# A change to a kernel

A Trainium2 kernel in Tile. Each change is traced through the code before it is run; then its result is given, and at the end why.

## The inputs

From the reference program:

~~~python
D_MODEL = 1024
BATCH = 1
SEQ = 2048
DEPTH = 1
DEC_BATCH = 1
DEC_SEQ = 256
PAST_LEN = 128
HEAD_DIM = 64
M_HEADS = 8
M_WIDTH = M_HEADS * HEAD_DIM
A_HEADS = 8
A_KV_HEADS = 2
A_WIDTH = A_HEADS * HEAD_DIM
KV_WIDTH = A_KV_HEADS * HEAD_DIM
MIX_WIDTH = M_WIDTH + A_WIDTH
N_GATES = 4 * M_HEADS
IN_COLS = 4 * M_WIDTH + N_GATES + A_WIDTH + 2 * KV_WIDTH
D_FF = 2816
CONV_W = 3
GRID_W = 64
CHUNK = 64
Q_BLOCK = 128
ROPE_THETA = 10000.0
EPS = 1e-6
kernel_name = "hybrid_mlstm_gqa_convffn_encoder"
_drawn_inputs = setup_inputs
def setup_inputs(seed: int = 0) -> dict:
    key = jax.random.key(seed)
    ks = jax.random.split(key, 20)
    nrm = jax.random.normal
    f32 = jnp.float32
    forget_bias = jnp.tile(jnp.linspace(3.0, 6.0, M_HEADS, dtype=f32), 2)
    b_gates = jnp.concatenate([
        0.1 * nrm(ks[0], (DEPTH, 2 * M_HEADS), f32),
        forget_bias[None] + 0.1 * nrm(ks[1], (DEPTH, 2 * M_HEADS), f32),
    ], axis=-1)
    conv_center = jnp.array([0.0, 1.0, 0.0], f32).reshape(1, 3, 1)
    return {
        "x_prompt": nrm(ks[2], (BATCH, SEQ, D_MODEL), f32),
        "x_sample": nrm(ks[3], (DEC_BATCH, DEC_SEQ, D_MODEL), f32),
        "w_in": nrm(ks[4], (DEPTH, D_MODEL, IN_COLS), f32) * D_MODEL ** -0.5,
        "b_gates": b_gates,
        "mh_norm_w": 1.0 + 0.05 * nrm(ks[5], (DEPTH, M_WIDTH), f32),
        "q_norm_w": 1.0 + 0.05 * nrm(ks[6], (DEPTH, HEAD_DIM), f32),
        "k_norm_w": 1.0 + 0.05 * nrm(ks[7], (DEPTH, HEAD_DIM), f32),
        "w_out": nrm(ks[8], (DEPTH, MIX_WIDTH, D_MODEL), f32) * MIX_WIDTH ** -0.5,
        "norm1_w": 1.0 + 0.05 * nrm(ks[9], (DEPTH, D_MODEL), f32),
        "norm2_w": 1.0 + 0.05 * nrm(ks[10], (DEPTH, D_MODEL), f32),
        "w_up": nrm(ks[11], (DEPTH, D_MODEL, 2 * D_FF), f32) * D_MODEL ** -0.5,
        "conv_w": conv_center + 0.3 * nrm(ks[12], (DEPTH, CONV_W, 2 * D_FF), f32),
        "conv_b": 0.01 * nrm(ks[13], (DEPTH, 2 * D_FF), f32),
        "w_down": nrm(ks[14], (DEPTH, D_FF, D_MODEL), f32) * D_FF ** -0.5,
        "final_norm_w": 1.0 + 0.05 * nrm(ks[15], (D_MODEL,), f32),
    }
def setup_inputs(seed=0):
    import zlib
    import numpy as np
    out = dict(_drawn_inputs(seed))
    spreads = {}
    factors = {'q_norm_w': 8.0, 'k_norm_w': 8.0, 'conv_b': 7.639, 'mh_norm_w': 3.215}
    for name, (base, spread) in spreads.items():
        noise = np.random.default_rng([zlib.crc32(name.encode()), seed]).standard_normal(out[name].shape)
        drawn = base * np.exp(spread * noise) if base else spread * noise
        out[name] = __import__('jax').numpy.asarray(drawn.astype(out[name].dtype))
    for name, factor in factors.items():
        out[name] = (out[name] * factor).astype(out[name].dtype)
    return out
~~~

## The kernel

This version passes the check below. Parts that the changes do not touch are left out, as marked.

~~~python
from contextlib import ExitStack
import numpy as np
import concourse.bass as bass
import concourse.tile as tile
from concourse import mybir
from concourse.masks import make_identity
F32 = mybir.dt.float32
F32R = mybir.dt.float32r
AF = mybir.ActivationFunctionType
ALU = mybir.AluOpType
AX = mybir.AxisListType
PSUM = bass.MemoryType.PSUM
DRAM = bass.MemoryType.DRAM
P = 128
D = 1024
NCC = D // P
T1, T2 = 2048, 256
T = T1 + T2
NT = T // P
NT1 = T1 // P
HD = 64
FF = 2816
NFC = FF // P
EPS = 1e-6
NEG = -1e30
ACOL = 2048
MPRI = 2000
STORE = "sync"
SCB = 2
MB = 2
MJ = 1
BLK = 768
BT = 256
NB = T // BT
NTB = 8
CX = 6
WU = {1: 2, 2: 4}
NX0 = 2
NPC = 1
WSTEP = 2
MXE = 2
LASTP = 3
OW3 = 3
OTB = 3
MXB = 8
LAGO = 2
AB = 3
NH = 386
NW = 2 * NH + 1
DT = (0, 2 * NH, 2 * NH + BLK, T)
APRI = 1000
WB = 8
RST = 512
QZB = 1
S1B = 2
DMB = 3
KWB = 2
CSTEPS = 52
ORDER = (0, 1, 2, 3, 4, 5, 8, 6, 7)
TDVE = 6
LEAD = 1.3
WD = 4
YB = 4
UB = 6
RW = 4
PO = 4
PB = 4
PEB = 2
XB = 4
PLAG = 3
ZT = 3
SG = 3
RS = 2
TP = 4
V, G = "vector", "gpsimd"
P1 = ((V, V),) * 7
LOP = ()
DLAG = 6
SEGS = ((0, NT1), (NT1, NT))
def f32(ap):
    return ap.bitcast(F32)
class Ctx:
    pass
def rstd_of(g, pool, ms, n, name):
    nc = g.nc
    r = pool.tile([P, n], F32, tag="rstd", name=name)
    nc.gpsimd.tensor_scalar(r, ms, EPS, None, ALU.add)
    nc.gpsimd.tensor_tensor(r, r, g.mhalf[:, 0:n], ALU.pow)
    return r
def split(g, hi, lo, src, r, col=None):
    nc = g.nc
    nc.sync.dma_start(r, src)
    nc.scalar.activation(hi, r, AF.Copy, scale=1.0 if col is None else col)
    if col is None:
        nc.vector.tensor_tensor(lo, r, f32(hi), ALU.subtract)
    else:
        nc.vector.scalar_tensor_tensor(lo, r, col, f32(hi), ALU.mult, ALU.subtract)
def load_split(g, hi, lo, src, pool, name, step, col=None, bufs=2):
    n = src.shape[-1]
    for k in range(0, n, step):
        r = pool.tile([P, step], F32, tag="raw", name=f"{name}_{k}", bufs=bufs)
        split(g, hi[:, k:k + step], lo[:, k:k + step], src[:, k:k + step], r, col)
def rstd_bc(g, sp, pp, sqs, n, ptag, name, bufs=1, act=False):
    nc = g.nc
    k = n // P
    ps = pp.tile([P, 512], F32, tag=ptag, name="rs_" + name, bufs=bufs)
    for t in range(k):
        for i, sq in enumerate(sqs):
            nc.tensor.matmul(ps[:, 504 + 2 * t:506 + 2 * t], sq[:, t * P:(t + 1) * P], g.ones, start=i == 0,
                             stop=i == len(sqs) - 1)
    r = sp.tile([P, 4], F32, tag="rcol", name="rcol_" + name)[:, 0:k]
    if act:
        sr = sp.tile([P, 4], F32, tag="rcol0", name="rcol0_" + name, bufs=1)[:, 0:k]
        nc.scalar.activation(sr, ps[:, 504:504 + 2 * k].rearrange("p (t o) -> p t o", o=2)[:, :, 0], AF.Sqrt, bias=g.eps)
    nc.vector.tensor_scalar(r, ps[:, 504:504 + 2 * k].rearrange("p (t o) -> p t o", o=2)[:, :, 0], EPS, None, ALU.add)
    if act:
        v, r = r, sr
        u = sp.tile([P, 4], F32, tag="rcol1", name="rcol1_" + name, bufs=1)[:, 0:k]
        nc.vector.reciprocal(r, r)
        nc.vector.scalar_tensor_tensor(u, r, -0.5, r, ALU.mult, ALU.mult)
        nc.vector.tensor_tensor(u, u, v, ALU.mult)
        nc.vector.scalar_tensor_tensor(r, u, 1.5, r, ALU.add, ALU.mult)
    else:
        nc.gpsimd.tensor_tensor(r, r, g.mhalf[:, 0:k], ALU.pow)
    for t in range(k):
        nc.tensor.matmul(ps[:, t * P:(t + 1) * P], r[:, t:t + 1].to_broadcast([P, P]), g.ident, start=True, stop=True)
    return ps[:, 0:n]
def phase_a(g, tc, sw, st_x, after_x, after_mm, after_pj):
    nc = g.nc
    with ExitStack() as st:
        sp = st.enter_context(tc.tile_pool(name="a_s", bufs=2, reuse_waits="tile"))
        cp = st.enter_context(tc.tile_pool(name="a_c", bufs=1, reuse_waits="tile"))
        pp = st.enter_context(tc.tile_pool(name="a_p", bufs=2, space=PSUM, reuse_waits="tile"))
        st_f = st.enter_context(ExitStack())
        wp = st_f.enter_context(tc.tile_pool(name="a_w", bufs=1, reuse_waits="tile"))
        sf = st_f.enter_context(tc.tile_pool(name="a_f", bufs=2, reuse_waits="tile"))
        st_j = st.enter_context(ExitStack())
        pj_ = st_j.enter_context(tc.tile_pool(name="a_j", bufs=2, space=PSUM, reuse_waits="tile"))
        sx = st_x.enter_context(tc.tile_pool(name="a_x", bufs=2, side="right", reuse_waits="tile"))
        pp.tile([P, 2, P], F32R, tag="pk", name="place_pk")
        pj_.tile([P, 1024], F32, tag="pj", name="place_pj", bufs=3)
        qkw = cp.tile([P, 2, HD], F32, name="qkw")
        rot = cp.tile([P, 2, HD], F32, name="rot")
        tab = cp.tile([P, NT1, 2, 2, HD], F32, name="tab")
        bgb = cp.tile([P, 32], F32, name="bgb")
        gps = [cp.tile([P, 2, 64], F32, name=f"gp{k}") for k in range(3)]
        ws = [wp.tile([P, 2, 800], F32R, name=f"w_a{c}") for c in range(NCC)]
        nTs, ms1 = {}, {}
        order = list(range(NT1, NT)) + list(range(NT1))
        first = [sw.tile([P, D], F32, tag="w", name=f"first{k}", bufs=WB) for k in range(8)]
        xw = [first[k].rearrange("p (c t) -> p c t", c=NCC) for k in range(NX0)]
        def front(i):
            b, o = i // 2, i % 2
            nT = nTs[i] = sf.tile([P, NCC, 2, P], F32R, tag="nT", name=f"n1T{i}", bufs=3)
            n = order.index(i)
            x = xw[n] if n < NX0 else sx.tile([P, NCC, P], F32, tag="x", name=f"x{i}", bufs=3)
            nc.sync.dma_start(x, g.xA[i])
            nc.scalar.activation(nT[:, :, 0, :], x, AF.Copy)
            nc.vector.tensor_tensor(nT[:, :, 1, :], x, f32(nT[:, :, 0, :]), ALU.subtract)
        def norm(i):
            b, o = i // 2, i % 2
            xr = sx.tile([P, D], F32, tag="xr", name=f"xr{i}", bufs=2)
            nc.sync.dma_start(xr, g.xR[i])
            g.st.dma_start(g.n1_d[b, :, :, o], f32(nTs[i]))
            z = sp.tile([P, 2], F32, tag="ms1", name=f"ms1_{i}", bufs=4)
            nc.scalar.activation(xr, xr, AF.Square, scale=1.0 / 32.0, accum_out=z[:, 0:1])
            nc.gpsimd.tensor_scalar(z[:, 0:1], z[:, 0:1], EPS, None, ALU.add)
            nc.gpsimd.tensor_scalar(z[:, 1:2], z[:, 0:1], EPS, None, ALU.mult)
            nc.gpsimd.tensor_tensor(g.rt[:, i:i + 1], z[:, 0:1], g.mhalf[:, 0:1], ALU.pow)
            ms1[i] = z
        def weights(cs):
            for c in cs:
                r = first[NX0 + c] if NX0 + c < 8 else sx.tile([P, D], F32, tag="x", name=f"ra{c}", bufs=3)
                split(g, ws[c][:, 0, :], ws[c][:, 1, :], g.w_a[c], r[:, 0:800], g.n1w[:, c:c + 1])
# ... lines 175 to 189 left out
        def tables2(n):
            eng = nc.vector if n.start < TDVE else nc.gpsimd
            for a in (1, 0):
                for r, t in enumerate((qkw, rot)):
                    eng.tensor_tensor(tab[:, n, a, r, :], tab[:, n, 0, r, :],
                                            t[:, a:a + 1, :].to_broadcast([P, n.stop - n.start, HD]), ALU.mult)
        def mm(*tiles):
            pjs = [pj_.tile([P, 1024], F32, tag="pj", name=f"pj{i}", bufs=3) for i in tiles]
# ... lines 198 to 209 left out
        def post1(i, pj):
            ri = g.rt[:, i:i + 1]
            u = pj[:, 0:640].rearrange("p (h d) -> p h d", d=HD)
            xh = sp.tile([P, 10, HD], F32, tag="xh", name=f"xh{i}", bufs=1)
            nc.scalar.activation(xh, u, AF.Square, scale=0.125)
            v = sp.tile([P, 2, 2, HD], F32R, tag="v", name=f"v{i}", bufs=2)
# ... lines 216 to 220 left out
            ms = sp.tile([P, 10], F32, tag="ms10", name=f"ms10_{i}")
            nc.vector.tensor_reduce(ms, xh, AX.X, ALU.add)
            r = sp.tile([P, 10], F32, tag="rstd", name=f"rqk{i}")
# ... lines 224 to 228 left out
            t1 = sp.tile([P, 10, HD], F32, tag="t1", name=f"t1_{i}")
            t2 = sp.tile([P, 10, HD], F32, tag="t2", name=f"t2_{i}", bufs=1)
# ... lines 231 to 235 left out
                    def half(t, z):
                        return t.rearrange("p h (r z f) -> p h r z f", r=2, z=2)[:, :, :, z, :]
# ... lines 238 to 242 left out
            qz = sp.tile([P, 8, P], F32R, tag="qz", name=f"qz{i}", bufs=2)
# ... lines 244 to 246 left out
            kz = sp.tile([P, 2, P], F32R, tag="kz", name=f"kz{i}", bufs=1)
# ... lines 248 to 250 left out
        def gates(i0, n):
            f = g.gtm[:, i0:i0 + n, 1, :]
            t4 = sp.tile([P, 4, 4, 16], F32, tag="t4", name=f"t4_{i0}", bufs=1)
# ... lines 254 to 264 left out
            for i in range(i0, i0 + n):
# ... lines 266 to 268 left out
                pg = pp.tile([40, 2, P], F32, tag="pk", name=f"pg{i}")
# ... lines 270 to 276 left out
        def post2(i, kz):
            pk = pp.tile([P, 2, P], F32R, tag="pk", name=f"pk{i}")
            kT = sp.tile([P, 2, P], F32R, tag="kT", name=f"kT{i}")
            for a in range(2):
                nc.tensor.transpose(pk[:, a, :], kz[:, a, :], g.identr)
            nc.scalar.activation(kT, f32(pk), AF.Copy)
            nc.scalar.dma_start(g.k_d[:, :, i * P:(i + 1) * P].rearrange("g p t -> p g t"), f32(kT))
# ... lines 284 to 320 left out
def gate_math(g, tc):
# ... lines 322 to 330 left out
    with ExitStack() as st:
        sp = st.enter_context(tc.tile_pool(name="g_s", bufs=1, side="right", reuse_waits="tile"))
        pp = st.enter_context(tc.tile_pool(name="g_p", bufs=1, space=PSUM, side="right", reuse_waits="tile"))
        def tmt(name):
            return sp.tile([P, NT, 2, 8], F32, name=name)
        def select(name, pattern, base, cm):
            t = sp.tile([P, P], F32, name=name)
            nc.gpsimd.memset(t, 1.0)
            nc.gpsimd.affine_select(out=t, in_=t, compare_op=ALU.is_ge, fill=0.0, base=base, pattern=pattern,
                                    channel_multiplier=cm)
            return t
# ... lines 342 to 344 left out
        lfc = sp.tile([P, 2, NT, 8], F32, name="lfc")
        nc.gpsimd.tensor_copy(lfc.rearrange("p b n h -> p n b h"), gt[:, :, 1])
        pb = pp.tile([P, 2, NT, 8], F32, tag="pb", name="pb")
# ... lines 348 to 356 left out
        mt = sp.tile([P, 2, NT, 8], F32, name="mt")
        for i0 in range(0, NT, 6):
            pt = pp.tile([P, 6, 64], F32, tag="pt", name=f"gpt{i0}")
# ... lines 360 to 363 left out
        nm = sp.tile([P, 2, NT, 8], F32, name="nm")
        nc.vector.tensor_tensor(nm, b.rearrange("p n b h -> p b n h"), mt, ALU.subtract)
        pe = []
        for d in range(2):
            pe.append(pp.tile([P, 2, NT, 8], F32, tag="pb" if d else "pt", name=f"pe{d}"))
# ... lines 369 to 372 left out
        mp, nml = sp.tile([P, 2, NT, 8], F32, name="mp"), sp.tile([P, 2, NT, 8], F32, name="nml")
# ... lines 374 to 379 left out
        def tok(k):
            return g.tm[:, :, k].rearrange("p n b h -> p b n h")
# ... lines 382 to 385 left out
        nc.scalar.activation(tok(3), mt, AF.Exp, scale=-1.0)
# ... lines 387 to 393 left out
        nmp = sp.tile([P, NT, 17], F32, name="nmp")
# ... lines 395 to 397 left out
        for i0 in range(0, NT, 4):
            n = min(4, NT - i0)
            pt = pp.tile([17, 4, P], F32, tag="pt", name=f"gnt{i0}")
            for i in range(i0, i0 + n):
                nc.tensor.transpose(pt[:, i - i0, :], nmp[:, i], g.ident)
            st_ = sp.tile([17, 4, P], F32, tag="nst", name=f"nst{i0}", bufs=2)
            nc.scalar.activation(st_[:, 0:n], pt[:, 0:n], AF.Copy)
            g.st.dma_start(g.nm_d[i0:i0 + n].rearrange("n r l -> r n l"), st_[:, 0:n])
def attention(g, tc, s1, s2, pp):
    nc = g.nc
    sp = s1
# ... lines 409 to 415 left out
    def load_kv(grp, k0, k1, after=None):
# ... lines 417 to 419 left out
        sp = s2 if n == NT1 else s1
        kv[(grp, k0)] = parts = []
        for t0 in range(0, n, 4):
            m = min(4, n - t0)
            s = f"{n}_{t0}"
            kk = sp.tile([P, m * P], F32R, tag="kk" + s, name=f"kk{grp}_{s}", bufs=1)
            kl1 = sp.tile([65, m * P], F32R, tag="kl1" + s, name=f"kl1{grp}_{s}", bufs=1)
            vv = sp.tile([P, m, P], F32R, tag="vv" + s, name=f"vv{grp}_{s}", bufs=1)
            vl = sp.tile([P, m, HD], F32R, tag="vl" + s, name=f"vl{grp}_{s}", bufs=1)
# ... lines 429 to 442 left out
    def part(s):
        t, r = 0, []
        for q in s.qs:
            r.append((t, q))
            t += q[2] - q[1]
        return r
    qzs = {}
    def load_q(n):
        if n in qzs or n >= len(hbs):
            return
        t = 0
        qz = qzs[n] = sp.tile([P, 4, P], F32R, tag="qz", name=f"bq{n}", bufs=QZB)
        for h, q0, q1 in hbs[n][1]:
            nc.sync.dma_start(f32(qz[:, t:t + q1 - q0]), g.q_d[h, q0:q1].rearrange("n p d -> p n d"))
            t += q1 - q0
    def prep(n):
# ... lines 459 to 469 left out
        pq = pp.tile([P, 1024], F32R, tag="sc", name="pq" + s.nm)
# ... lines 471 to 473 left out
        s.qq = sp.tile([P, 512], F32R, tag="qq", name="qq" + s.nm, bufs=2)
        nc.scalar.activation(s.qq[:, 0:s.N], f32(pq[:, 0:s.N]), AF.Copy)
        s.qm = sp.tile([65, 512], F32R, tag="qm", name="qm" + s.nm, bufs=2)
        nc.scalar.activation(s.qm[0:HD, 0:s.N], f32(pq[0:HD, 0:s.N]), AF.Copy)
        s.mx = sp.tile([P, 4, 2], F32, tag="mx", name="mx" + s.nm, bufs=2)
# ... lines 479 to 482 left out
    def maxstep(s):
        t0, z0 = s.todo.pop(0)
        ps = pp.tile([P, 1024], F32, tag="sc", name=f"px{s.nm}_{t0}_{z0}")
# ... lines 486 to 497 left out
    def prep2(s):
        nq = s.nq
        s.m4 = sp.tile([P, 4], F32, tag="m4", name="m4" + s.nm, bufs=2)
        nc.vector.tensor_reduce(s.m4[:, 0:nq], s.mx[:, 0:nq, 0:s.nsp], AX.X, ALU.max)
        m4r = sp.tile([P, 4], F32R, tag="m4r", name="m4r" + s.nm, bufs=2)
        nc.vector.tensor_scalar(m4r[:, 0:nq], s.m4[:, 0:nq], -1.0, None, ALU.mult)
        pr = pp.tile([P, 1024], F32, tag="sc", name="pr" + s.nm)
        for t in range(nq):
            nc.tensor.matmul(pr[:, t * P:(t + 1) * P], m4r[:, t:t + 1].to_broadcast([P, P]), g.identr, start=True,
                             stop=True)
        nc.scalar.activation(s.qm[HD:HD + 1, 0:s.N], pr[HD:HD + 1, 0:s.N], AF.Copy)
    def scores(s, kp):
        kk, kl1 = s.kv[kp // 2][0:2]
        ps = pp.tile([P, 1024], F32, tag="sc", name=f"ps{s.nm}_{kp}")
# ... lines 512 to 516 left out
        pe = sp.tile([P, 1024], F32, tag="pe", name=f"pe{s.nm}_{kp}", bufs=PEB)
        x = sp.tile([P, 2, 1024], F32R, tag="px", name=f"xx{s.nm}_{kp}", bufs=XB)
# ... lines 519 to 522 left out
    def values(s, kp, x):
        if kp == 0:
            s.pv = pp.tile([P, 512], F32, tag="pv", name="pv" + s.nm, bufs=1)
        vv, vl = s.kv[kp // 2][2:4]
        for z in range(2):
            kt = 2 * kp + z
            x1, x2 = (x[:, a, z * 512:(z + 1) * 512] for a in range(2))
            nc.tensor.matmul(s.pv, vv[:, kt % 4, :], x1, start=kt == 0, stop=False)
            nc.tensor.matmul(s.pv[0:HD], vl[:, kt % 4, :], x1, start=False, stop=False)
            nc.tensor.matmul(s.pv, vv[:, kt % 4, :], x2, start=False, stop=kt == s.nk - 1)
    def fin1(s):
        s.o1 = sp.tile([P, 256], F32, tag="o1", name="o1" + s.nm, bufs=1)
        if s.n == len(hbs) - 3:
            g.hold = s.o1
        s.rs = sp.tile([P, 256], F32, tag="rs", name="rs" + s.nm, bufs=1)
        for z in range(2):
            for r, o in ((0, s.o1), (HD, s.rs)):
                nc.scalar.activation(o[HD * z:HD * z + HD], s.pv[r:r + HD, 256 * z:256 * z + 256], AF.Copy)
# ... lines 541 to 563 left out
    def drain():
        b, kp, x = pend.pop(0)
        values(b, kp, x)
        if kp == b.nk // 2 - 1:
            fin1(b)
            fins.append(b)
# ... lines 570 to 574 left out
        for kp in range(nkp):
# ... lines 576 to 597 left out
def mlstm(g, tc, s1, sp, sw, sn, pj_, pm):
    nc = g.nc
    mhw = s1.tile([P, 4], F32, tag="mhw", name="mhw", bufs=1)
# ... lines 601 to 605 left out
    def weights(p):
        s = Pair()
        s.p = p
        s.hs = slice(2 * p, 2 * p + 2)
        s.w = [sw.tile([P, 2, 512], F32R, tag="w", name=f"wm{p}_{c}", bufs=WB) for c in range(NCC)]
        for c in range(NCC):
            load_split(g, s.w[c][:, 0, :], s.w[c][:, 1, :], g.w_m[p, c], g.raw, f"rm{p}_{c}", RST,
                       g.n1w[:, c:c + 1])
        s.kT, s.qb, s.va, s.C, s.kw = [], [], [], [], {}
        for i in range(NT):
            s.C.append(sp.tile([P, 2, 65], F32, tag="C", name=f"C{p}_{i}", bufs=NT))
        for b in range(NB):
            s.kT.append(s1.tile([P, BT], F32, tag="kT", name=f"mkT{p}_{b}", bufs=NB))
            s.qb.append(s1.tile([P, 2, 2, P], F32, tag="qb", name=f"qb{p}_{b}", bufs=NB))
            s.va.append(s1.tile([P, 2, 2, 65], F32, tag="va", name=f"va{p}_{b}", bufs=NB))
        return s
    def steps():
        for c in range(NCC):
            for o in range(2):
                for k, ah in enumerate(((0, 0), (0, 1), (1, 0))):
                    yield c, o, k, ah
    def proj(s, b):
        nm = f"{s.p}_{b}"
        nT = [sn.tile([P, 2, 2, P], F32R, tag="nT", name=f"mn{nm}_{c}", bufs=NTB) for c in range(NCC)]
        for c in range(NCC):
            nc.sync.dma_start(f32(nT[c]), g.n1_d[b, :, c])
        pj = pj_.tile([P, 2, BT], F32, tag="mj", name="mj" + nm, bufs=MJ)
# ... lines 633 to 640 left out
        og = s1.tile([P, 2, P], F32, tag="og", name="og" + nm, bufs=1)
        pv = pj_.tile([P, 2, BT], F32, tag="mj", name="mv" + nm, bufs=MJ)
# ... lines 643 to 652 left out
    def proj_halves(s, b, w0, name):
        nm = f"{s.p}_{b}"
        nT = [sn.tile([P, 2, 2, P], F32R, tag="nT", name=f"{name}n{nm}_{c}", bufs=NTB) for c in range(NCC)]
        for c in range(NCC):
            nc.sync.dma_start(f32(nT[c]), g.n1_d[b, :, c])
        pj = pj_.tile([P, 2, BT], F32, tag="mj", name=name + nm, bufs=MJ)
        for c, o, k, (a, h) in steps():
            nc.tensor.matmul(pj[:, o].rearrange("p (n t) -> p n t", t=P), s.w[c][:, a, w0 + o * P:w0 + (o + 1) * P], nT[c][:, :, h, :],
                             start=(c + o + k == 0), stop=(c == NCC - 1 and k == 2 and o == 1))
        return pj
    def proj_kv(s, b):
        pj = proj_halves(s, b, 0, "mj")
        nc.scalar.activation(s.kT[b], pj[:, 0], AF.Copy)
        s.vT = s1.tile([P, BT], F32, tag="og", name=f"vT{s.p}_{b}", bufs=1)
        nc.scalar.activation(s.vT, pj[:, 1], AF.Copy)
    def vback(s, b):
        pt = pm.tile([P, 2, P], F32, tag="m", name=f"mvt{s.p}_{b}")
        for o in range(2):
            nc.tensor.transpose(pt[:, o], s.vT[:, o * P:(o + 1) * P], g.ident)
        for o in range(2):
            nc.scalar.activation(s.va[b][:, o, :, 0:64], pt[:, o].rearrange("p (h d) -> p h d", h=2), AF.Copy,
                                 scale=g.rt[:, 2 * b + o:2 * b + o + 1])
        nc.gpsimd.memset(s.va[b][:, :, :, 64:65], 1.0)
    def proj_qo(s, b):
# ... lines 677 to 681 left out
        og = s.og[b] = s1.tile([P, BT], F32, tag="ogT", name=f"ogT{s.p}_{b}", bufs=OTB)
        rb = s1.tile([P, 2, P], F32, tag="og", name=f"rb{b}", bufs=1)
        nc.sync.dma_start(rb, g.nm_d[2 * b:2 * b + 2, 16].unsqueeze(0).to_broadcast([P, 2, P]))
        nc.vector.tensor_tensor(og, pj[:, 1], rb.rearrange("p n t -> p (n t)"), ALU.mult)
        nc.scalar.activation(og, og, AF.Tanh, scale=0.5)
        w = mhw[:, s.p:s.p + 1]
        nc.vector.tensor_scalar(og, og, w, w, ALU.mult, ALU.add)
    def projT(s, b):
        nm = f"{s.p}_{b}"
        pt = pm.tile([P, 2, P], F32, tag="m", name="mt" + nm)
        for o in range(2):
            nc.tensor.transpose(pt[:, o], s.kT[b][:, o * P:(o + 1) * P], g.ident)
        kt = s1.tile([P, 2, P], F32, tag="kt", name="mkt" + nm, bufs=1)
        nc.scalar.activation(kt, pt, AF.Copy)
        for o in range(2):
            i = 2 * b + o
            kw = s.kw[i] = s1.tile([P, 2, 2, 64], F32, tag="kw", name=f"kw{s.p}_{i}", bufs=KWB)
# ... lines 699 to 701 left out
    def upd(s, i):
        nm = f"{s.p}_{i}"
        kw = s.kw.pop(i)
        pu = pm.tile([P, 2, 130], F32, tag="m", name="mu" + nm)
# ... lines 706 to 714 left out
    def recur(s):
        for (c0, c1) in SEGS:
            for k in range(c1 - c0 - 1):
                for d in range(2):
                    c = c0 + k if d == 0 else c1 - 1 - k
                    nx = c + 1 if d == 0 else c - 1
                    nc.vector.scalar_tensor_tensor(s.C[nx][:, d, :], s.C[c][:, d, :], g.dec[:, s.p, d, c:c + 1],
                                                   s.C[nx][:, d, :], ALU.mult, ALU.add)
    def out_a(s, i):
        nm = f"{s.p}_{i}"
        o = Pair()
        o.dm = sp.tile([P, 2, 2, P], F32, tag="dm", name="dm" + nm, bufs=DMB)
# ... lines 727 to 735 left out
        if s.p < LASTP:
            if i % 2 == 0:
                s.og = s1.tile([P, 2, P], F32, tag="ogT", name="ogr" + nm, bufs=OTB)
# ... lines 739 to 741 left out
    def out_b(s, i, o):
        nm = f"{s.p}_{i}"
        pS = pm.tile([P, 2, P], F32, tag="m", name="mS" + nm)
# ... lines 745 to 750 left out
        pI = pm.tile([P, 2, 2, 65], F32, tag="m", name="mI" + nm)
# ... lines 752 to 754 left out
        o.s1 = sp.tile([P, 2, 2, 65], F32, tag="s1", name="s1" + nm, bufs=S1B)
        nc.vector.tensor_tensor(o.s1, pI.rearrange("p h d e -> p d h e"),
                                tm[:, i, 2, :, s.hs].unsqueeze(3).to_broadcast([P, 2, 2, 65]), ALU.mult)
    def out_c(s, i, o):
        nm = f"{s.p}_{i}"
        s1 = o.s1
        pN = pm.tile([P, 2, 2, 65], F32, tag="m", name="mN" + nm)
# ... lines 762 to 765 left out
        dn = sp.tile([P, 2, 2], F32, tag="dn", name="dn" + nm, bufs=4)
# ... lines 767 to 771 left out
        hh = o.hh = sp.tile([P, 2, 64], F32, tag="hh", name="hh" + nm, bufs=DLAG)
        nc.vector.tensor_tensor(hh, s1[:, 0, :, 0:64], s1[:, 1, :, 0:64], ALU.add)
        ms = sp.tile([P, 2], F32, tag="mms", name="mms" + nm, bufs=4)
# ... lines 775 to 780 left out
    def out_d(s, b, os2):
        nm = f"{s.p}_{b}"
        pT = pm.tile([P, 2, P], F32, tag="m", name="mT" + nm)
        for k, o in enumerate(os2):
            nc.tensor.transpose(pT[:, k], o.hh.rearrange("p h d -> p (h d)"), g.ident)
        mx = sp.tile([P, 2, P], F32, tag="mmx", name="mmx" + nm, bufs=1)
        if s.p < LASTP:
            nc.scalar.activation(mx, pT, AF.Copy, scale=mhw[:, s.p:s.p + 1])
        else:
            nc.vector.tensor_tensor(mx.rearrange("p n t -> p (n t)"), pT.rearrange("p n t -> p (n t)"), s.og[b], ALU.mult)
        (nc.scalar if s.p < LASTP else nc.sync).dma_start(g.mix_d[b, :, s.p], mx.rearrange("p n t -> p (n t)"))
# ... lines 792 to 843 left out
def phase_c(g, sn, sp, pp, wps):
# ... lines 845 to 847 left out
    def weights(c):
        wo.append([wps[c // 4].tile([P, 2, 512], F32R, tag="w", name=f"wo{c}_{k}", bufs=WB) for k in range(2)])
        for k, w in enumerate(wo[c]):
            t = g.raw.tile([P, 512], F32, tag="raw", name=f"ro{c}_{k}", bufs=2)
            split(g, w[:, 0, :], w[:, 1, :], g.w_out[0, c * P:c * P + P, 512 * k:512 * k + 512], t)
    def mix(b, c):
        if ORDER.index(b) % 2:
            m = sp.tile([P, 2, BT], F32R, tag="mx", name=f"cmx{b}_{c}", bufs=MXB)
        else:
            m = sn.tile([P, 2, BT], F32R, tag="nT", name=f"cmx{b}_{c}", bufs=NTB)
        if (b, c) == (ORDER[6], 0):
            nc.gpsimd.tensor_copy(m[0:1, 1, 0:1], g.hold[0:1, 0:1])
        nc.sync.dma_start(f32(m[:, 1]), g.mix_d[b, :, c])
        nc.scalar.activation(m[:, 0], f32(m[:, 1]), AF.Copy)
        nc.vector.tensor_tensor(m[:, 1], f32(m[:, 1]), f32(m[:, 0]), ALU.subtract)
        return m
    def loads(b):
        return [mix(b, c) for c in range(NCC - 1)]
    def loads2(b, mx):
        mx.append(mix(b, NCC - 1))
        i = ORDER.index(b)
        if i == NB - 1:
            x = [f32(sp.tile([P, 2, BT], F32R, tag="mx", name=f"cx{b}_{z}", bufs=MXB)) for z in range(4)]
        else:
            x = [sp.tile([P, 2, BT], F32, tag="x", name=f"cx{b}_{z}", bufs=CX) for z in range(2 if i == NB - 3 else 4)]
            x += [g.raw.tile([P, 512], F32, tag="raw", name=f"cx{b}_{z}", bufs=2).rearrange("p (o t) -> p o t", o=2)
                  for z in range(len(x), 4)]
        for z in range(4):
            nc.sync.dma_start(x[z], g.xT[b, :, 2 * z:2 * z + 2])
        return x
    def mm(b, zs, mx):
        pos = [pp.tile([P, 2, BT], F32, tag="po", name=f"po{b}_{z}") for z in zs]
        for cs in ((range(NCC),) if len(zs) == 1 else (range(NCC - 1), (NCC - 1,))):
            for po, z in zip(pos, zs):
                for o in range(2):
                    n = slice(((2 * z + o) % 4) * P, ((2 * z + o) % 4 + 1) * P)
                    for c in cs:
                        for k, (a, h) in enumerate(((0, 0), (0, 1), (1, 0))):
                            nc.tensor.matmul(po[:, o], wo[c][z // 2][:, a, n], mx[c][:, h, :],
                                             start=c + o + k == 0, stop=c == NCC - 1 and o == 1 and k == 2)
                    if o == 0 and len(zs) == 1:
                        yield None
        return pos
    def post(b, z, x, po, acc):
        nc.vector.tensor_tensor(x[z], po, x[z], ALU.add)
        g.st.dma_start(g.x1_d[b, :, 2 * z:2 * z + 2], x[z])
        q = acc if z == 0 else sp.tile([P, 2, BT], F32, tag="sq", name=f"csq{b}_{z}", bufs=1)
        nc.scalar.activation(q, x[z], AF.Square, scale=1.0 / 32.0)
        if z == 3 and b == ORDER[-1]:
            g.last_sq = q
        elif z:
            nc.vector.tensor_tensor(acc, acc, q, ALU.add)
    def tail(b, x, acc):
        if b == ORDER[-1]:
            sqs = [acc[:, 0], acc[:, 1], g.last_sq[:, 0], g.last_sq[:, 1]]
        else:
            nc.vector.tensor_tensor(acc[:, 0], acc[:, 0], acc[:, 1], ALU.add)
            sqs = [acc[:, 0]]
        r = rstd_bc(g, sp, pp, sqs, BT, "r", f"c{b}", act=b == ORDER[-1])
        for z in range(4):
            for o in range(2):
                nc.vector.scalar_tensor_tensor(x[z][:, o], x[z][:, o], g.n2w[:, 2 * z + o:2 * z + o + 1],
                                               r, ALU.mult, ALU.mult)
            (nc.gpsimd if b == ORDER[-1] else g.st).dma_start(g.n2_d[:, 2 * z:2 * z + 2, b * BT:(b + 1) * BT], x[z])
        g.normed.add(b)
# ... lines 913 to 918 left out
    for i, b in enumerate(ORDER):
        yield 2 * b
        mx = pre.pop(b) if b in pre else loads(b)
        x = loads2(b, mx)
        if i + 1 < NB and i + 1 != 6 and 2 * ORDER[i + 1] in g.mixed5:
            pre[ORDER[i + 1]] = loads(ORDER[i + 1])
        for zs in ((0, 1), (2,), (3,)) if i == NB - 2 else ((0,), (1,), (2,), (3,)):
            pos = yield from mm(b, zs, mx)
            if zs[0] == 0:
                if prev is not None:
                    tail(*prev)
                acc = sp.tile([P, 2, BT], F32, tag="acc", name=f"cacc{b}", bufs=1)
            for z, po in zip(zs, pos):
                post(b, z, x, po, acc)
            if zs[-1] < 3:
                yield None
        prev = (b, x, acc)
    g.c_end = lambda: tail(*prev)
OPS = ("11", "21", "t2", "t1", "t3", "22", "t4")
EARLY, MID, LATE = OPS[:3], OPS[3:4], OPS[4:]
ND = T // BLK
NG = NFC // 2
SMB = 4
ACB = 2
SQB = 4
WSD = ("t2", "t1", "t3", "22")
DOPS = ("11", "21", "22", "t1", "t3", "t2", "t4")
def n2_ops(pool, b, which):
    return {k: pool.tile([P, NCC // 2, 2, NH], F32R, tag="n" + k, name=f"n{k}_{b}", bufs=1) for k in which}
# ... lines 948 to 961 left out
SUMS = {"t1": (0, 0), "t3": (0, 1), "t4": (1, 0), "t2": (1, 1)}
def n2_sums(g, pool, b, c, engs=("vector",) * 4):
    nc = g.nc
    n = (DT[b + 1] - DT[b]) // 2
    rs = []
    for k in range(2):
        r = pool.tile([P, D], F32, tag="raw", name=f"rn{b}_{c}_{k}", bufs=RW)[:, 0:2 * n].rearrange("p (h t) -> p h t", h=2)
        nc.sync.dma_start(r, g.n2_d[:, c + NCC // 2 * k, DT[b]:DT[b + 1]].rearrange("p (h t) -> p h t", h=2))
        rs.append(r)
    (b11, b12), (b21, b22) = ((r[:, 0], r[:, 1]) for r in rs)
    for eng, (o, p, q) in zip(engs, ((b11, b12, b11), (b12, b22, b12), (b22, b22, b11), (b21, b21, b22))):
        getattr(nc, eng).tensor_tensor(o, p, q, ALU.subtract)
    for k in range(2):
        g.st.dma_start(g.n2t_d[b, k, :, c, :, 0:n], rs[k])
def w_sums(g, sa, a11, a12, a21, a22, dst, nm):
    nc = g.nc
    h = D // 2
    x, y = (sa.tile([P, D], F32, tag="sum", name=f"tw{k}_{nm}", bufs=SMB) for k in range(2))
    t2, t1, t3, t4 = x[:, 0:h], x[:, h:D], y[:, 0:h], y[:, h:D]
    for o, p, q, op in ((t1, a21, a22, ALU.add), (t2, t1, a11, ALU.subtract),
                        (t3, a11, a21, ALU.subtract), (t4, a12, t2, ALU.subtract)):
        nc.vector.tensor_tensor(o, p, q, op)
    for k, t in enumerate((x, y)):
        g.st.dma_start(dst[:, 2 * k:2 * k + 2], t.rearrange("p (k n) -> p k n", k=2))
    return x, y
def split_w(g, pool, src, nm):
    nc = g.nc
    m = src.shape[-1] // (D // 2)
    w = pool.tile([P, m, 2, NCC // 2, P], F32R, tag=f"w{m}", name="w" + nm, bufs=WU[m])
    hi, lo = (w[:, :, a].rearrange("p m c n -> p m (c n)") for a in range(2))
    src = src.rearrange("p (m n) -> p m n", m=m)
    nc.scalar.activation(hi, src, AF.Copy)
    nc.vector.tensor_tensor(lo, src, f32(hi), ALU.subtract)
    return [w[:, i] for i in range(m)]
class UpPair:
    def __init__(s, g, s1, ps, b, jj):
        s.g, s.nc, s.s1, s.ps, s.pc, s.b, s.jj = g, g.nc, s1, ps, ps, b, jj
        s.n = (DT[b + 1] - DT[b]) // 2
        s.nm = f"{b}_{jj}"
        r1 = s.raw(1)
        s.nc.sync.dma_start(r1, g.w_up[jj].rearrange("p c n -> p (c n)"))
        s.r1 = r1
        s.w = dict(zip(("11", "21"), split_w(g, s1, r1, "a" + s.nm)))
        s.p1 = s.bank("a")
    def raw(s, k, n=D):
        return s.s1.tile([P, D], F32, tag="raw", name=f"ru{k}_{s.nm}", bufs=RW)[:, 0:n]
    def bank(s, k):
        return (s.pc if k == "c" else s.ps).tile([P, 512], F32, tag="p", name=f"p{k}_{s.nm}", bufs=PB)[:, 0:s.n]
    def mul(s, p, k, ops, add=False):
        w = s.w.pop(k)
        for c in range(NCC // 2):
            for i, (aa, bb) in enumerate(((0, 0), (0, 1), (1, 0))):
                s.nc.tensor.matmul(p, w[:, aa, c, :], ops[k][:, c, bb, 0:s.n], start=c == 0 and i == 0 and not add,
                                   stop=c == NCC // 2 - 1 and i == 2, skip_group_check=add)
    def copy(s, o, p):
        s.nc.scalar.activation(o, p, AF.Copy)
    def add(s, o, p, q):
        s.nc.vector.tensor_tensor(o, p, q, ALU.add)
    def sums(s, sa):
        g, h, nc = s.g, D // 2, s.nc
        dst = g.wsu_d[s.jj // 2]
        if s.b:
            s.x, s.y = (sa.tile([P, D], F32, tag="sum", name=f"rs{k}_{s.nm}", bufs=SMB) for k in range(2))
# ... lines 1025 to 1059 left out
    def second(s, ops):
        s.p2 = s.bank("b")
        s.mul(s.p2, "21", ops)
def n2_block(g, sl, b):
    ops = {}
    for k, e in zip(OPS, P1):
        ops.update(n2_ops(sl[k], b, [k]))
        n2_load(g, ops, b, k, engs=e)
    return ops
def phase_d(g, tc, s1, sm, sw, pd, ops, first):
    nc = g.nc
    with ExitStack() as st:
        sr = st.enter_context(tc.tile_pool(name="d_l", bufs=1, side="right", reuse_waits="tile"))
        sl = {k: s1 if k in EARLY else sm if k in MID else sr for k in OPS}
        pp = st.enter_context(tc.tile_pool(name="d_p", bufs=2, space=PSUM, reuse_waits="tile"))
        with g.su as su:
            up_phase(g, tc, su, s1, sw, sl, (pd, pp), ops, first)
        down_phase(g, tc, st, s1, sl, (pp, pd))
def up_phase(g, tc, st, s1, sw, sl, banks, ops, first):
    nc = g.nc
    sa = st.enter_context(tc.tile_pool(name="d_a", bufs=1, reuse_waits="tile"))
    sp = st.enter_context(tc.tile_pool(name="d_s", bufs=2, reuse_waits="tile"))
# ... lines 1082 to 1087 left out
    cw = sa.tile([P, 4, 2 * NFC], F32, name="cw")
    nc.sync.dma_start(cw, g.conv)
    NC = NW - BLK
    carry = sa.tile([P, 2 * NFC, NC], F32, name="carry")
    H = BLK // 2
    def begin(b, gi):
        if (b, gi) == (0, 0):
            return first
        prs = [UpPair(g, s1, banks[k], b, 2 * gi + NFC * (1 - k)) for k in range(2)]
        for p in prs:
            p.mul(p.p1, "11", opsb[b])
        for p in prs:
            p.second(opsb[b])
        return prs
    def rest(b, gi, prs):
        if (b, gi) != (0, 0):
            for p in prs:
                p.sums(sw)
        o = NC if b else 1
        nn = DT[b + 1] - DT[b]
        us = [[sp.tile([P, NW], F32, tag="u", name=f"u{b}_{p.jj + k}", bufs=UB) for k in range(2)] for p in prs]
        for k in range(6):
            for p, u in zip(prs, us):
                p.step(k, opsb[b], sa, *(x[:, o:o + nn] for x in u))
        return us
    def conv(b, jj, u, y):
        if b:
            nc.scalar.activation(u[:, 0:NC], carry[:, jj, :], AF.Copy)
        if b < ND - 1:
            nc.scalar.activation(carry[:, jj, :], u[:, BLK:NW], AF.Copy)
        nc.scalar.activation(y, u[:, 1:1 + BLK], AF.Identity, scale=cw[:, 1, jj:jj + 1], bias=cw[:, 3, jj:jj + 1])
        cut = T1 - b * BLK
        if cut < BLK:
            yc = sp.tile([P, 2], F32, tag="yc", name=f"yc{b}_{jj}", bufs=2)
# ... lines 1122 to 1125 left out
        if cut < BLK:
            for t, k in ((cut - 1, 0), (cut, 2)):
                nc.scalar.activation(y[:, t:t + 1], u[:, t + k:t + k + 1], AF.Identity,
                                     scale=cw[:, k, jj:jj + 1], bias=yc[:, t - cut + 1:t - cut + 2])
    def gate(b, gi, us):
        yg, ya = (sa.tile([P, 2, 2, H], F32, tag="y", name=f"y{k}{b}_{gi}", bufs=YB) for k in "ga")
        for y, u, jj in ((yg, us[0], 2 * gi + NFC), (ya, us[1], 2 * gi)):
            for k in range(2):
                conv(b, jj + k, u[k], y[:, k].rearrange("p z n -> p (z n)"))
# ... lines 1135 to 1137 left out
        for k, src in (("11", ya[:, 0, 0]), ("21", ya[:, 1, 0]), ("22", ya[:, 1, 1])):
            g.st.dma_start(g.act_d[b, DOPS.index(k), :, gi], src)
        ts = sa.tile([P, 4, H], F32, tag="ts", name=f"ts{b}_{gi}", bufs=1)
        nc.vector.tensor_tensor(ts[:, 0:2], ya[:, :, 1], ya[:, 0], ALU.subtract)
        nc.vector.tensor_tensor(ts[:, 2], ya[:, 1, 1], ts[:, 0], ALU.subtract)
        nc.vector.tensor_tensor(ts[:, 3], ya[:, 1, 0], ts[:, 2], ALU.subtract)
        g.st.dma_start(g.act_d[b, 3:7, :, gi].rearrange("k p n -> p k n"), ts)
    opsb = {0: ops}
    seq = [(b, gi) for b in range(ND) for gi in range(NG)]
    prs = begin(0, 0)
    for i, (b, gi) in enumerate(seq):
        if b < ND - 1 and SG <= gi < SG + NCC // 2:
            n2_sums(g, s1, b + 1, gi - SG)
        k = (gi - 1) // 2 + (0 if b == 1 else NG // 2)
        if b and gi % 2 and k < NG or (b, gi) == (2, NG - 1):
            k = NG - 1 if gi == NG - 1 else k
            r = [s1.tile([P, D], F32, tag="raw", name=f"rd{k}_{z}", bufs=RW) for z in range(2)]
            for z in range(2):
                nc.sync.dma_start(r[z], g.w_down[0, (2 * k + z) * P:(2 * k + z + 1) * P, :])
            h = D // 2
            w_sums(g, sw, r[0][:, 0:h], r[1][:, 0:h], r[0][:, h:D], r[1][:, h:D],
                   g.wsd_d[:, :, k].rearrange("k p n -> p k n"), f"d{k}")
        us = rest(b, gi, prs)
        if i + 1 < len(seq):
            nb, ng = seq[i + 1]
            if nb not in opsb:
                opsb[nb] = n2_block(g, sl, nb)
            prs = begin(nb, ng)
        gate(b, gi, us)
def down_phase(g, tc, st, s1, sl, banks):
    nc = g.nc
    sp = st.enter_context(tc.tile_pool(name="e_s", bufs=2, reuse_waits="tile"))
    KB = BLK // BT
    H = BLK // 2
    hd = D // 2
    Z = (slice(0, H), slice(H, BLK))
    turn = [0]
    def act_tile(b, k, g0, g1):
        key = OPS[turn[0] % len(OPS)]
        t = n2_ops(sl[key], ND + turn[0], [key])[key]
        turn[0] += 1
        src = g.act_d[b, DOPS.index(k)]
        for z in range(0, g1 - g0, 2):
            m = min(2, g1 - g0 - z)
            hi, lo = (t[:, z:z + m, a, 0:H] for a in range(2))
            nc.sync.dma_start(f32(lo), src[:, g0 + z:g0 + z + m])
            nc.scalar.activation(hi, f32(lo), AF.Copy)
            nc.vector.tensor_tensor(lo, f32(lo), f32(hi), ALU.subtract)
        return t
    def wts(b, k, g0, g1):
        r = s1.tile([P, 2, hd], F32, tag="raw", name=f"re{b}_{k}_{g0}", bufs=RW)[:, 0:g1 - g0]
        if k in WSD:
            nc.sync.dma_start(r, g.wsd_d[WSD.index(k), :, g0:g1])
        else:
            c0, j0 = {"11": (0, 0), "21": (0, 1), "t4": (hd, 1)}[k]
            src = g.w_down[0].rearrange("(q two p) n -> two p q n", two=2, p=P)
            nc.sync.dma_start(r, src[j0, :, g0:g1, c0:c0 + hd])
        return split_w(g, s1 if g1 - g0 == 2 else sp, r.rearrange("p m n -> p (m n)"), f"e{b}_{k}_{g0}")
    def square(accs, b, c, z, sms, end):
        a = accs[c][:, Z[z]]
        first = not sms
        q = sp.tile([P, H], F32, tag=f"sm{z}" if first else "sq", name=f"sq{b}_{c}_{z}", bufs=1 if first else SQB)
        nc.scalar.activation(q, a, AF.Square, scale=1.0 / 32.0)
        if first or end and c == NCC - 1:
            sms.append(q)
        else:
            (nc.vector if end else nc.gpsimd).tensor_tensor(sms[0], sms[0], q, ALU.add)
        if not end:
            nc.scalar.activation(a, a, AF.Copy, scale=g.fw[:, c:c + 1])
    def finish(accs, b, z, sms, bank):
        r = rstd_bc(g, sp, bank, sms, H, "p", f"d{b}_{z}", bufs=4)
        def out(c):
            a = accs[c][:, Z[z]]
            if (b, z) == (ND - 1, 0) and c >= HALF:
                nc.vector.scalar_tensor_tensor(a, a, g.fw[:, c:c + 1], r, ALU.mult, ALU.mult)
            else:
                nc.vector.tensor_tensor(a, a, r, ALU.mult)
            g.st.dma_start(g.yT[c, :, b * BLK + z * H:b * BLK + (z + 1) * H], a)
        for c in range(NCC):
            out(c)
    HALF = NCC // 2
    for b in range(ND):
        accs = []
        for c in range(NCC):
            a = sp.tile([P, KB, BT], F32, tag=f"acc{c}", name=f"acc{b}_{c}", bufs=ACB)
# ... lines 1223 to 1226 left out
        def newbanks(pool, nm):
            return [pool.tile([P, 512], F32, tag="p", name=f"p{nm}{b}_{c}", bufs=4)[:, 0:H] for c in range(HALF)]
        def add(ps, c0, z, fin):
            for c in range(HALF):
                a = accs[c0 + c][:, Z[z]]
                nc.vector.tensor_tensor(a, ps[c], a, ALU.add)
                if fin:
                    square(accs, b, c0 + c, z, sms[z], b == ND - 1 and c0 == HALF and z == 0)
        def mul(ps, k, more):
            for g0, g1 in ((0, 4), (4, 8), (8, NG)):
                t = act_tile(b, k, g0, g1)
                ws = [(z, wts(b, k, z, min(z + 2, g1))) for z in range(g0, g1, 2)]
                steps = [(z + i, w[i], c) for z, w in ws for i in range(len(w)) for c in range(HALF)]
                if (b, k, g1) == (ND - 1, "t4", NG):
                    steps.sort(key=lambda v: v[2])
                for gi, w, c in steps:
                    for m, (aa, bb) in enumerate(((0, 0), (0, 1), (1, 0))):
                        nc.tensor.matmul(ps[c], w[:, aa, c, :], t[:, gi - g0, bb, 0:H],
                                         start=gi == 0 and m == 0 and not more,
                                         stop=gi == NG - 1 and m == 2, skip_group_check=more)
# ... lines 1247 to 1265 left out
def body(tc, aps, phases="abcd"):
# ... lines 1267 to 1269 left out
    g.st = getattr(nc, STORE)
    g.__dict__.update(aps)
    with ExitStack() as st:
        dp = st.enter_context(tc.tile_pool(name="dram", bufs=1, space=DRAM))
        kp = st.enter_context(tc.tile_pool(name="konst", bufs=1))
        def pool(stack, name, **kw):
            return stack.enter_context(tc.tile_pool(name=name, reuse_waits="tile", **kw))
        def dram(name, shape):
            setattr(g, name, dp.tile(shape, F32, name=name))
        dram("n1_d", [NB, P, NCC, 2, 2, P])
        dram("n2_d", [P, NCC, T])
        dram("n2t_d", [len(DT) - 1, 2, P, NCC // 2, 2, NH])
        dram("mix_d", [NB, P, NCC, BT])
        dram("x1_d", [NB, P, NCC, BT])
        dram("wsu_d", [NFC, P, 4, D // 2])
        dram("wsd_d", [4, P, NG, D // 2])
        dram("act_d", [ND, 7, P, NG, BLK // 2])
        dram("q_d", [8, NT, P, P])
        dram("k_d", [2, P, T])
        dram("v_d", [2, P, NT, 2, HD])
        dram("nm_d", [NT, 17, P])
        dram("og_d", [4, NB, P, 2, P])
        g.ident = kp.tile([P, P], F32, name="ident")
        make_identity(nc, g.ident)
        g.identr = kp.tile([P, P], F32R, name="identr")
        nc.vector.tensor_copy(g.identr, g.ident)
        g.mhalf = kp.tile([P, 16], F32, name="mhalf")
        nc.gpsimd.memset(g.mhalf, -0.5)
        g.eps = kp.tile([P, 1], F32, name="eps")
        nc.gpsimd.memset(g.eps, EPS)
        g.ones = kp.tile([P, 2], F32, name="ones")
        nc.gpsimd.memset(g.ones, 1.0)
        nw = kp.tile([P, 3, NCC], F32, name="nw")
        nc.sync.dma_start(nw, g.norms)
        g.n1w, g.n2w, g.fw = (nw[:, k] for k in range(3))
        s_wo = st.enter_context(ExitStack())
        with ExitStack() as s2:
            ab = pool(s2, "ab", bufs=1)
            g.tm = ab.tile([P, NT, 4, 2, 8], F32, name="tm")
            g.rt = ab.tile([P, NT], F32, name="rt")
            g.rh = ab.tile([P, NT], F32, name="rh")
            g.dec = ab.tile([P, 4, 2, NT], F32, name="dec")
            sw = pool(s_wo, "m_w", bufs=1, side="right")
            g.raw = pool(s_wo, "m_r", bufs=2, side="right")
            s_m = s2.enter_context(ExitStack())
            with ExitStack() as s3:
                rp = pool(s3, "rowp", bufs=1)
                g.rows = rp.tile([40, 2, T], F32, name="rows")
                g.lnr = rp.tile([P, NT], F32, name="lnr")
                g.gtm = rp.tile([P, NT, 2, 16], F32, name="gtm")
                def after_x():
                    g.sn = pool(s_wo, "m_n", bufs=1, side="right")
                def after_mm():
                    g.sm = pool(s_m, "m_s", bufs=2, side="right")
                def after_pj():
                    g.pj = pool(s_m, "m_j", bufs=MJ, space=PSUM, side="right")
# ... lines 1326 to 1332 left out
            def after_m():
                s_m.close()
                sc = pool(s_wo, "c_s", bufs=2, side="right")
                pc = pool(s_wo, "c_p", bufs=2, space=PSUM, side="right")
                g.s_sw = s_wo.enter_context(ExitStack())
                swo = pool(g.s_sw, "wo", bufs=1, side="right")
                return phase_c(g, g.sn, sc, pc, (sw, swo))
# ... lines 1340 to 1404 left out
def rope_table():
    row = np.repeat(np.arange(T1 // 64, dtype=np.float32), 64)
    col = np.tile(np.arange(64, dtype=np.float32), T1 // 64)
    inv = (np.float32(10000.0) ** (-np.arange(16, dtype=np.float32) / np.float32(16))).astype(np.float32)
    ar, ac = row[:, None] * inv, col[:, None] * inv
    ang = np.concatenate([ar, ar, ac, ac], axis=-1)
    sgn = np.repeat(np.array([-1, 1, -1, 1], np.float32), 16)
    return np.ascontiguousarray(np.stack([np.cos(ang), np.sin(ang) * sgn], axis=1).astype(np.float32))
_OUTS = [("yT", (NCC, P, T))]
# ... lines 1414 to 1416 left out
    def col(v):
        return v.reshape(-1, P).T
# ... lines 1419 to 1435 left out
def kernel(**inputs):
# ... lines 1437 to 1441 left out
    for n, a in arrays.items():
        aps[n] = nc.dram_tensor(n, a.shape, mybir.dt.from_np(a.dtype), kind="ExternalInput").ap()
    for n, s in _OUTS:
        aps[n] = nc.dram_tensor(n, s, F32, kind="ExternalOutput").ap()
# ... lines 1446 to 1451 left out
~~~

## The check

Each version is built for the chip and then run in the instruction-level simulator with its race detector on. The run must end, and the outputs must be finite and agree with the reference within bounds. A version can fail by a data race, a semaphore race, a deadlock, NaN or inf, wrong values, a read of memory that it has not written, or a refusal by the build. The simulator fills memory that was never written with NaN and refuses most reads of bytes that still belong to an earlier tile. Tile gives a tile its slot at its first write; tiles of one tag take their slots in the order in which the code first writes them, while other ready work may be reordered; a deadlock over slots is found when the kernel is built.

## Change 1, to the kernel above

~~~diff
--- before.py
+++ after.py
@@ -70,6 +70,7 @@
 PLAG = 3
 ZT = 3
 SG = 3
+LS = (8, 10, 12, 14)
 RS = 2
 TP = 4
 V, G = "vector", "gpsimd"
@@ -100,31 +101,33 @@
     for k in range(0, n, step):
         r = pool.tile([P, step], F32, tag="raw", name=f"{name}_{k}", bufs=bufs)
         split(g, hi[:, k:k + step], lo[:, k:k + step], src[:, k:k + step], r, col)
-def rstd_bc(g, sp, pp, sqs, n, ptag, name, bufs=1, act=False):
-    nc = g.nc
-    k = n // P
+def square_sums(g, pp, sqs, k, ptag, name, bufs=1):
     ps = pp.tile([P, 512], F32, tag=ptag, name="rs_" + name, bufs=bufs)
     for t in range(k):
         for i, sq in enumerate(sqs):
-            nc.tensor.matmul(ps[:, 504 + 2 * t:506 + 2 * t], sq[:, t * P:(t + 1) * P], g.ones, start=i == 0,
-                             stop=i == len(sqs) - 1)
+            g.nc.tensor.matmul(ps[:, 504 + 2 * t:506 + 2 * t], sq[:, t * P:(t + 1) * P], g.ones, start=i == 0,
+                               stop=i == len(sqs) - 1)
+    return ps, ps[:, 504:504 + 2 * k].rearrange("p (t o) -> p t o", o=2)[:, :, 0]
+def rstd_bc(g, sp, pp, sqs, n, ptag, name, bufs=1):
+    nc = g.nc
+    k = n // P
+    ps, q = square_sums(g, pp, sqs, k, ptag, name, bufs)
     r = sp.tile([P, 4], F32, tag="rcol", name="rcol_" + name)[:, 0:k]
-    if act:
-        sr = sp.tile([P, 4], F32, tag="rcol0", name="rcol0_" + name, bufs=1)[:, 0:k]
-        nc.scalar.activation(sr, ps[:, 504:504 + 2 * k].rearrange("p (t o) -> p t o", o=2)[:, :, 0], AF.Sqrt, bias=g.eps)
-    nc.vector.tensor_scalar(r, ps[:, 504:504 + 2 * k].rearrange("p (t o) -> p t o", o=2)[:, :, 0], EPS, None, ALU.add)
-    if act:
-        v, r = r, sr
-        u = sp.tile([P, 4], F32, tag="rcol1", name="rcol1_" + name, bufs=1)[:, 0:k]
-        nc.vector.reciprocal(r, r)
-        nc.vector.scalar_tensor_tensor(u, r, -0.5, r, ALU.mult, ALU.mult)
-        nc.vector.tensor_tensor(u, u, v, ALU.mult)
-        nc.vector.scalar_tensor_tensor(r, u, 1.5, r, ALU.add, ALU.mult)
-    else:
-        nc.gpsimd.tensor_tensor(r, r, g.mhalf[:, 0:k], ALU.pow)
+    nc.vector.tensor_scalar(r, q, EPS, None, ALU.add)
+    nc.gpsimd.tensor_tensor(r, r, g.mhalf[:, 0:k], ALU.pow)
     for t in range(k):
         nc.tensor.matmul(ps[:, t * P:(t + 1) * P], r[:, t:t + 1].to_broadcast([P, P]), g.ident, start=True, stop=True)
     return ps[:, 0:n]
+def late_scale(g, s1, b, z):
+    nc = g.nc
+    t = s1.tile([P, D], F32, tag="raw", name=f"nl{b}_{z}", bufs=RW)
+    x, r = t[:, 0:2 * BT].rearrange("p (o n) -> p o n", o=2), t[:, 2 * BT:3 * BT]
+    nc.gpsimd.dma_start(x, g.x1_d[b, :, 2 * z:2 * z + 2])
+    nc.gpsimd.dma_start(r.rearrange("p (t q) -> p t q", q=P), g.rl_d[:].unsqueeze(0).to_broadcast([P, BT // P, P]))
+    for o in range(2):
+        nc.scalar.activation(x[:, o], x[:, o], AF.Copy, scale=g.n2w[:, 2 * z + o:2 * z + o + 1])
+        nc.gpsimd.tensor_tensor(x[:, o], x[:, o], r, ALU.mult)
+    nc.gpsimd.dma_start(g.n2_d[:, 2 * z:2 * z + 2, b * BT:(b + 1) * BT], x)
 def phase_a(g, tc, sw, st_x, after_x, after_mm, after_pj):
     nc = g.nc
     with ExitStack() as st:
@@ -899,16 +902,18 @@
             nc.vector.tensor_tensor(acc, acc, q, ALU.add)
     def tail(b, x, acc):
         if b == ORDER[-1]:
-            sqs = [acc[:, 0], acc[:, 1], g.last_sq[:, 0], g.last_sq[:, 1]]
-        else:
-            nc.vector.tensor_tensor(acc[:, 0], acc[:, 0], acc[:, 1], ALU.add)
-            sqs = [acc[:, 0]]
-        r = rstd_bc(g, sp, pp, sqs, BT, "r", f"c{b}", act=b == ORDER[-1])
+            _, q = square_sums(g, pp, [acc[:, 0], acc[:, 1], g.last_sq[:, 0], g.last_sq[:, 1]], BT // P, "r", f"c{b}")
+            nc.scalar.activation(g.rcol, q, AF.Identity, bias=g.eps)
+            nc.gpsimd.tensor_tensor(g.rcol, g.rcol, g.mhalf[:, 0:BT // P], ALU.pow)
+            nc.gpsimd.dma_start(g.rl_d.rearrange("t p -> p t"), g.rcol)
+            return
+        nc.vector.tensor_tensor(acc[:, 0], acc[:, 0], acc[:, 1], ALU.add)
+        r = rstd_bc(g, sp, pp, [acc[:, 0]], BT, "r", f"c{b}")
         for z in range(4):
             for o in range(2):
                 nc.vector.scalar_tensor_tensor(x[z][:, o], x[z][:, o], g.n2w[:, 2 * z + o:2 * z + o + 1],
                                                r, ALU.mult, ALU.mult)
-            (nc.gpsimd if b == ORDER[-1] else g.st).dma_start(g.n2_d[:, 2 * z:2 * z + 2, b * BT:(b + 1) * BT], x[z])
+            g.st.dma_start(g.n2_d[:, 2 * z:2 * z + 2, b * BT:(b + 1) * BT], x[z])
         g.normed.add(b)
     for c in range(NCC):
         weights(c)
@@ -1148,6 +1153,8 @@
     for i, (b, gi) in enumerate(seq):
         if b < ND - 1 and SG <= gi < SG + NCC // 2:
             n2_sums(g, s1, b + 1, gi - SG)
+        if b == 0 and gi in LS:
+            late_scale(g, s1, ORDER[-1], LS.index(gi))
         k = (gi - 1) // 2 + (0 if b == 1 else NG // 2)
         if b and gi % 2 and k < NG or (b, gi) == (2, NG - 1):
             k = NG - 1 if gi == NG - 1 else k
@@ -1288,6 +1295,7 @@
         dram("k_d", [2, P, T])
         dram("v_d", [2, P, NT, 2, HD])
         dram("nm_d", [NT, 17, P])
+        dram("rl_d", [BT // P, P])
         dram("og_d", [4, NB, P, 2, P])
         g.ident = kp.tile([P, P], F32, name="ident")
         make_identity(nc, g.ident)
@@ -1297,6 +1305,7 @@
         nc.gpsimd.memset(g.mhalf, -0.5)
         g.eps = kp.tile([P, 1], F32, name="eps")
         nc.gpsimd.memset(g.eps, EPS)
+        g.rcol = kp.tile([P, BT // P], F32, name="rcol")
         g.ones = kp.tile([P, 2], F32, name="ones")
         nc.gpsimd.memset(g.ones, 1.0)
         nw = kp.tile([P, 3, NCC], F32, name="nw")
~~~

### Trace

1. The hunks, in the diff's order.
   - A constant `LS = (8, 10, 12, 14)` is added beside `SG`.
   - `square_sums` is cut out of `rstd_bc`. It holds the PSUM tile `rs_...` and its columns 504 and up. The `act` branch goes, and with it tags `rcol0` and `rcol1`.
   - `late_scale` is new. It takes a `raw` slot of `s1` and reads `x1_d`, `rl_d` and `n2w`. It writes `n2_d[:, 2z:2z+2, block b]` through gpsimd.
   - In `tail`, the last block now writes `g.rcol` and `rl_d` and returns. It no longer writes `n2_d` or calls `g.normed.add`.
   - `up_phase` calls `late_scale` when `b == 0 and gi in LS`, with `z = LS.index(gi)`.
   - `rl_d` [2, 128] in DRAM and `g.rcol` [P, 2] in `konst` are allocated.

2. `square_sums` with k = 2 writes columns 504:506 and 506:508, each pair started by `start=i == 0`. Does the second pair's start spoil the first sum? The Trainium skill says a first matmul clears the written-bits of the whole bank but not its data. The first pair has taken its last addition by then, so its numbers stay. The view takes columns 504 and 506, as before. For blocks other than the last, `rstd_bc` then runs the old non-act lines in the same order. Closed.

3. Are the operands of the new tail legal? ScalarE reads `q` from PSUM into `g.rcol` in SBUF, with `g.eps` [P, 1] as bias and Identity as function. That gives mean square + EPS. GpSimd then raises SBUF operands [P, 2] to -0.5, with `mhalf` memset to -0.5. No GpSimd operand lies in PSUM. The mean is right because the squares carry scale 1/32, so 1/1024 in all. The four square slices cover z = 0..2 through `acc` and z = 3 through `last_sq`. Closed.

4. Does `rl_d` carry the right layout? `g.rl_d.rearrange("t p -> p t")` receives `g.rcol` [128, 2], so `rl_d[t, p]` is the scale of token 128t + p. The reader views `t[:, 512:768]` as [P, 2, 128] and broadcasts `rl_d` over partitions. Column 128t + q thus gets token 128t + q. The store and the loads are both DMAs through DRAM, and the Trainium skill orders such a pair only by the completion semaphore. Tile tracks the DRAM tile and places that wait, provided the store is traced first. The call of `g.c_end` is in omitted lines, so that trace order stays unseen.

5. `late_scale` shapes: `raw` is [P, 1024]. x takes 0:512 as [P, 2, 256] and r takes 512:768, which are disjoint. `x1_d[b, :, 2z:2z+2]` is [P, 2, 256], which matches. ScalarE scales by `n2w` column 2z+o, and GpSimd multiplies two SBUF tensors of 256. The product is x1 * n2w * rstd, as the removed path gave. The destination `n2_d[:, 2z:2z+2, 1792:2048]` for b = 7 is in bounds. Within one call the arithmetic is right.

6. Could the additional `raw` tile jam the four slots? It is loaded, scaled, stored and released without needing a later `raw` tile. At its call the previous `begin` has already converted each r1 by `split_w`. The omitted `step` lines may hold others, but none of them is created between the load and the store here. No cycle appears in the printed lines.

7. Who still writes `n2_d` for the last block? `ORDER[-1]` = 7, tokens 1792:2048. The old tail wrote all of z = 0..3, channels 0..7. The new tail returns before that loop, so `late_scale` is the only printed writer. How many times does it run? FF = 2816 gives NFC = 22 and NG = 11. `seq` is `for b in range(ND) for gi in range(NG)`, so gi runs 0..10.
   - First trips: gi = 0..7, no call.
   - gi = 8: z = 0, channels 0 and 1.
   - gi = 9: none.
   - gi = 10: z = 1, channels 2 and 3.
   - gi = 12 and gi = 14: never reached. With b = 1 the guard `b == 0` is false.

   So z = 2 and z = 3 are never emitted, and channels 4..7 at tokens 1792:2048 get no write.

8. Is NG really 11? The `w_down` preparation agrees. For b = 1 and odd gi, k = 0..4. For b = 2, k = 5..9, and gi = 10 gives k = 10. That makes 11 pairs of 128 rows, which is 2816. The count stands.

9. Are those bytes read? DT = (0, 772, 1540, 2304). At b = 0, gi = 3..6, `n2_sums(g, s1, 1, c)` reads 772:1540, which does not touch block 7. At b = 1, gi = 3, `n2_sums(g, s1, 2, 0)` reads `n2_d[:, c + NCC // 2 * k, 1540:2304]`. With k = 0 that is channel 0, written at gi = 8 of b = 0. With k = 1 it is channel 4, whose columns 1792:2048 nothing wrote. gi = 4, 5 and 6 do the same for channels 5, 6 and 7. The following subtractions on `b21` and `b22` would use them, and the results go to `n2t_d`.

10. Could an omitted line write them? The omitted lines near `phase_c` contain the setup of its loop. The diff shows the old tail as the writer of this block and touches none of those lines, so no other writer is in evidence. `g.normed` no longer receives 7. Its readers are omitted and remain open.

11. Weighing: the arithmetic, PSUM use and slots close. The certain fault is that two of four `LS` entries lie beyond the last gi, so half of block 7's normalised channels is never written, yet it is loaded at b = 1, gi = 3 on every schedule. That memory holds the simulator's NaN fill, so a NaN report would be the same event. The first event is the read of unwritten DRAM. The forecast is failure by that read, with NaN as the near alternative.

Verdict before the run: it reads memory that it has not written, or goes out of bounds (chance of passing: 2 in 100).

### Result

The version produced NaN or inf.

~~~text
NonfiniteError: n2_d_61 has 32768 nan elements, 33.50785340314136%
~~~

## Trying a fix

Step 7 found it, with step 9's read. The 32768 nan elements are 128 partitions times block 7's 256 columns; 33.50785340314136% is 256 of the 764 columns 1540:2304 in one channel of n2_d. Four LS entries must fall within gi 0..10.

~~~diff
--- before.py
+++ after.py
@@ -71,5 +71,5 @@
 ZT = 3
 SG = 3
-LS = (8, 10, 12, 14)
+LS = (7, 8, 9, 10)
 RS = 2
 TP = 4
~~~

All four z values now run at b = 0, so channels 0 to 7 of block 7 are written before the n2_sums of b = 1 reads them. Each call still takes one raw slot, after the n2_sums of gi 3 to 6. The first call moves from gi = 8 to 7; the unprinted place of g.c_end and the raw tiles in the omitted steps are the remaining risks, both small. Chance of passing: 88 in 100.

The patched version passed the check.

The pass confirms that with all four `late_scale` calls in b = 0 the run ends with finite, agreeing outputs; the patched version was not run on a chip. The patch cures the fault. It keeps the move out of `tail` and gives up only the wider spacing of the calls. Widening the guard beyond b == 0 alone would not mend it: gi runs 0..10 at every b, so 12 and 14 are never reached.

## Why change 1 failed

The deciding rule comes from the code: with the guard `b == 0` as written, each of the four z must match a trip of `gi` that occurs with b == 0, and such a trip comes before the loads at b = 1. Before the change, `tail` wrote all four z in its own loop, whatever the trip count.

The NaN comes from the check's memory fill. A chip would take whatever HBM held there and compute from it; that harm follows from the code and was not run.

The trace in hindsight. The cause was right, but the predicted kind of failure was not. Step 11 said "failure by that read, with NaN as the near alternative"; the run reported NaN and no refused read. Steps 7, 8 and 9 decided the case, and their counts recompute correctly.

The failing run settles step 10 for the one channel that the message reports: no left-out line wrote its missing columns in time. Step 4 left open the trace order of the `rl_d` store, and step 10 the readers of `g.normed`. The patched version kept both as they were and passed. That settles the trace order, since a load of `rl_d` traced before its store would have met the NaN fill, and it shows no harm from `g.normed` in the simulator. Step 6 rested partly on left-out `step` lines; the pass shows no jam over the `raw` slots with four calls.

To carry over. When a producer is moved into a later loop and fired by a list of trip numbers, check each entry against the loop's real range, and check that every piece is written before the first trip that loads it.
